# A change to a kernel

A Trainium2 kernel in raw Bass. Each change is traced through the code before it is run; then its result is given, and at the end why.

## The inputs

From the reference program:

~~~python
D_MODEL = 1024
BATCH = 1
SEQ = 512
DEPTH = 1
N_META = 16
EPS = 1e-6
POOL_WINDOWS = (2, 4, 8, 16)
N_POOL_GROUPS = 4
D_POOL = D_MODEL // 2
POOL_GROUP = D_POOL // N_POOL_GROUPS
N_HEADS = 8
D_LAT = D_MODEL // 8
N_IDX_HEADS = 8
D_IDX = 32
INDEX_SCALE = (N_IDX_HEADS ** -0.5) * (D_IDX ** -0.5)
ATTN_SCALE = D_LAT ** -0.5
Q_BLOCK = 128
TOP_K_MAX = 256
D_CONV = D_MODEL // 2
CONV_WIDTH = 3
N_BRANCH = 3
D_FF = -(-8 * D_MODEL // (3 * 256)) * 256
SPLITS = (D_POOL, N_HEADS * D_LAT, D_LAT, N_IDX_HEADS * D_IDX, D_IDX,
          N_IDX_HEADS, D_CONV, D_CONV, D_CONV, N_BRANCH * D_MODEL)
N_IN = sum(SPLITS)
PLE_DIM = 256
HEAD_DIM = 64
FOX_HEADS = 8
SB_HEADS = 8
FOX_WIDTH = FOX_HEADS * HEAD_DIM
SB_WIDTH = SB_HEADS * HEAD_DIM
D_FF_2 = 2816
FORGET_BIAS_INIT = 2.0
IN_SIZES = (FOX_WIDTH, FOX_WIDTH, FOX_WIDTH, FOX_HEADS, SB_WIDTH, SB_WIDTH, SB_WIDTH, D_MODEL, D_MODEL)
IN_WIDTH = 3 * FOX_WIDTH + FOX_HEADS + 3 * SB_WIDTH + 2 * D_MODEL
def setup_inputs(seed=0):
    out = dict(first_inputs(seed))
    for name, value in second_inputs(seed + 1).items():
        if name != "x":
            out[name + "_2"] = value
    return out
def setup_inputs(seed=0):
    import zlib
    import numpy as np
    out = dict(_drawn_inputs(seed))
    spreads = {}
    factors = {'b_gate': 8.0,
     'kv_norm_g': 3.856,
     'ffn1_norm_2': 2.801,
     'forget_bias_2': 45.992,
     'q_norm_2': 8.0,
     'k_norm_2': 8.0,
     'ffn2_norm_2': 3.363,
     'ple_norm_2': 54.576}
    for name, (base, spread) in spreads.items():
        noise = np.random.default_rng([zlib.crc32(name.encode()), seed]).standard_normal(out[name].shape)
        drawn = base * np.exp(spread * noise) if base else spread * noise
        out[name] = __import__('jax').numpy.asarray(drawn.astype(out[name].dtype))
    for name, factor in factors.items():
        out[name] = (out[name] * factor).astype(out[name].dtype)
    return out
~~~

## The kernel

This version passes the check below. Parts that the changes do not touch are left out, as marked.

~~~python
from contextlib import ExitStack
import concourse.bass as bass
from concourse import mybir
F32 = mybir.dt.float32
F32R = mybir.dt.float32r
ACT = mybir.ActivationFunctionType
ALU = mybir.AluOpType
AX = mybir.AxisListType
P = 128
D = 1024
DK = D // P
T = 512
META = 16
TM = T + META
HALF = TM // 2
QB = T // P
CH = 2048
CW = CH // DK
EPS = 1e-6
HEADS = 8
D_LAT = 128
ATTN_SCALE = D_LAT ** -0.5
D_IDX = 32
INDEX_SCALE = HEADS ** -0.5 * D_IDX ** -0.5
TOP_K = T // 4
D_FF = 2816
FK = D_FF // P
# ... lines 28 to 34 stand in the diff
O_U, O_Q, O_C, O_QI, O_KI, O_CB, O_CC, O_CU, O_G = 0, 512, 1536, 1664, 1920, 1960, 2472, 2984, 3496
KW = D_IDX + HEADS
S_FQ, S_FK, S_FV, S_FL, S_SQ, S_SK, S_SV, S_GF, S_GS = 0, 512, 1024, 1536, 1544, 2056, 2568, 3080, 4104
C_LAT, C_QI, C_Q, C_U, C_CC, C_CU, C_CB, C_AC, C_GB, C_WB, C_O = 0, 1, 2, 6, 8, 10, 12, 14, 26, 30, 34
C_F = (38, 72, 135)
C_D = (60, 94, 157)
C_FQ, C_FK, C_FL, C_FV, C_SQ, C_SK, C_SV, C_GF, C_GS, C_MX, C_O2 = 106, 108, 110, 111, 113, 115, 117, 119, 123, 127, 131
C_PG, C_PP, N_CHUNKS = 169, 173, 174
V_N1, V_N2, V_FIN, V_F1, V_MX, V_F2, V_PL, V_BG, V_PS, V_CW, V_KV, V_QN, V_KN, V_ROWS, V_FP = (
    0, 8, 16, 24, 32, 40, 48, 56, 80, 84, 96, 97, 98, 99, 99)
SB_STEPS, _n = [], 0
# ... lines 46 to 50 left out
SCORES = [(q, h, k0, min(k0 + w, META + P * (q + 1)))
# ... lines 52 to 59 left out
def build(nc, I, out):
    with ExitStack() as ctx:
        def sb(name, shape, dt=F32):
            return ctx.enter_context(nc.sbuf_tensor(name, shape, dt))
        def sem(name):
            return ctx.enter_context(nc.semaphore(name))
        hT = sb("hT", [P, DK, TM])
        xh = sb("xh", [P, DK, TM], F32R)
        xl = sb("xl", [P, DK, TM], F32R)
        raw = sb("raw", [P, 2, CH])
        whi = sb("whi", [P, 2, CH], F32R)
        wlo = sb("wlo", [P, 2, CH], F32R)
# ... lines 72 to 77 stand in the diff
        identr = sb("identr", [P, P], F32R)
        ones = sb("ones", [P, P])
        onesblk = sb("onesblk", [P, P])
        causal = sb("causal", [P, P])
        causalr = sb("causalr", [P, P], F32R)
        strict = sb("strict", [P, P])
        strictr = sb("strictr", [P, P], F32R)
        eps = sb("eps", [P, 1])
        wi = sb("wi", [P, QB, HEADS])
        nmx = sb("nmx", [P, QB * HEADS])
        den = sb("den", [P, QB * HEADS])
        rden = sb("rden", [P, QB * HEADS])
# ... lines 90 to 96 stand in the diff
            n = 1
            for s in shape[1:]:
                n *= s
            assert off + n <= arena_cols, name
            return nc.alloc_sbuf_tensor_at(name, shape, dt, offset=start + 4 * off)
# ... lines 102 to 141 left out
        qF = at("qF", 0, [P, 4, T])
        kF = at("kF", 2048, [P, 4, T])
        qS = at("qS", 4096, [P, 4, T])
        kS = at("kS", 6144, [P, 4, T])
        yfh = at("yfh", 0, [P, 4, T], F32R)
# ... lines 147 to 165 stand in the diff
        sg = at("sg", 0, [P, DK, T])
        pTh = at("pTh", 4096, [P, 2, T], F32R)
        pTl = at("pTl", 5120, [P, 2, T], F32R)
        pt = at("pt", 6144, [P, QB, 256])
        ptT = at("ptT", 7168, [P, 2, T])
        ot = at("ot", 8192, [P, QB, D])
        ps = ctx.enter_context(nc.psum_tensor("ps", [P, 8, 512], F32))
        raw_in = [sem("raw_in0"), sem("raw_in1")]
        raw_taken = sem("raw_taken")
        w_hi = sem("w_hi")
        w_lo = sem("w_lo")
        tile_done = sem("tile_done")
        acc_free = sem("acc_free")
        consts, ones_done = sem("consts"), sem("ones_done")
        x_in, vec_in, misc_in = sem("x_in"), sem("vec_in"), sem("misc_in")
        x_turned, x_copied, vec_turned, vec_done = sem("x_turned"), sem("x_copied"), sem("vec_turned"), sem("vec_done")
        sq_done, ssum_done, xh_done, x_split = sem("sq_done"), sem("ssum_done"), sem("xh_done"), sem("x_split")
        ss_done, rt_done, rs_done = sem("ss_done"), sem("rt_done"), sem("rs_done")
        dve_seq = sem("dve_seq")
        act_seq = sem("act_seq")
        ks_hi, ks_lo, qi_hi, qst_hi, qst_lo, wi_turned, wi_done = (
            sem("ks_hi"), sem("ks_lo"), sem("qi_hi"), sem("qst_hi"), sem("qst_lo"), sem("wi_turned"), sem("wi_done"))
        s_ready, relu_done, score_acc = sem("s_ready"), sem("relu_done"), sem("score_acc")
        csq_done, css_done, crt_done, c_done, c_turned, ctok_done = (
            sem("csq_done"), sem("css_done"), sem("crt_done"), sem("c_done"), sem("c_turned"), sem("ctok_done"))
        pooled_done, mix_done, ah_done, a_split = sem("pooled_done"), sem("mix_done"), sem("ah_done"), sem("a_split")
        co_done, coh_done, co_split = sem("co_done"), sem("coh_done"), sem("co_split")
        sig_done, mul_done, m_done, mh_done, m_split = (
            sem("sig_done"), sem("mul_done"), sem("m_done"), sem("mh_done"), sem("m_split"))
        silu_done, h_done, h_hi, h_split = sem("silu_done"), sem("h_done"), sem("h_hi"), sem("h_split")
        xn_done, gain_done = sem("xn_done"), sem("gain_done")
# ... lines 197 to 213 stand in the diff
            if c == C_FL:
                return DK * HEADS
            for d in C_D:
                if d <= c < d + 12 and (c - d) % 3 == 2:
                    return DOWN_K[2] * CW
            return CH
        def raw_level(c, per, i):
# ... lines 221 to 226 stand in the diff
        block = ctx.enter_context(nc.Block())
        @block.sync
        def _(sp):
            def slot(c, k, w):
                return raw[:, c % 2, 0:k * w].rearrange("p (k n) -> p k n", k=k)
            def load(c, parts, per=0, i=None):
                if c >= 2:
                    sp.wait_ge(w_lo, lin(c - 1, per, i))
# ... lines 235 to 237 left out
            def square(c, w, at_col, per=0, i=None):
                s = slot(c, DK, CW)
                sel = slice(at_col, at_col + CW) if isinstance(at_col, int) else bass.ds(sp.snap(at_col), CW)
                load(c, [(s[:, 0:4], w[:, 0:4, sel]), (s[:, 4:8], w[:, 4:8, sel])], per, i)
            def two(c, wa, wb, at_col, per, i):
                s = slot(c, DK, CW)
                sel = bass.ds(sp.snap(at_col), CW)
                load(c, [(s[:, 0:4], wa[:, :, sel]), (s[:, 4:8], wb[:, :, sel])], per, i)
            def ffn(f, gate, up, down):
                with sp.Fori(0, FK // 2) as i:
                    for j in range(2):
                        c = C_F[f] + j
                        s = slot(c, DK, CW)
                        sel = bass.ds(sp.snap(i * CW + P * j), P)
                        load(c, [(s[:, :, 0:P], gate[:, :, sel]), (s[:, :, P:CW], up[:, :, sel])], 2, i)
                with sp.Fori(0, 2) as i:
                    for j in range(2):
                        sel = bass.ds(sp.snap(i * (2 * CW) + j * CW), CW)
# ... lines 256 to 325 left out
        def _(pool):
# ... lines 327 to 333 left out
            pool.affine_select(out=causal[:], in_=causal[:], compare_op=ALU.is_ge, fill=NEG, base=0, **tri).then_inc(consts, 1)
            pool.affine_select(out=strict[:], in_=strict[:], compare_op=ALU.is_ge, fill=NEG, base=-1, **tri).then_inc(consts, 1)
            for z, o in enumerate((0, HEAD_DIM)):
                pool.wait_ge(consts, 7 + z)
                pool.memset(onesblk[o:o + HEAD_DIM, o:o + HEAD_DIM], 1.0).then_inc(consts, 1)
            def low(c, per=0, i=None):
                n = n_cols(c)
                pool.wait_ge(w_hi, lin(c + 1, per, i))
                pool.tensor_tensor(wlo[:, c % 2, 0:n], raw[:, c % 2, 0:n], whi[:, c % 2, 0:n].bitcast(F32),
                                   ALU.subtract).then_inc(w_lo, 1)
            def run(c0, c1, body):
                with pool.Fori(0, (c1 - c0) // body) as i:
                    for j in range(body):
                        low(c0 + j, body, i)
            pool.wait_ge(consts, 9)
            low(C_LAT)
            low(C_QI)
            run(C_Q, C_D[0], 2)
            run(C_D[0], C_F[1], 6)
            run(C_F[1], C_D[1], 2)
            run(C_D[1], C_FQ, 6)
# ... lines 355 to 368 stand in the diff
        @block.tensor
        def _(pe):
            def passes(o, s, w_of, xhi, xlo, first, last):
                pe.matmul(o, w_of(whi), xhi, start=first, stop=False)
# ... lines 373 to 375 left out
                if t == 0:
                    pe.wait_ge(x_split, DK * X + k + 1)
            def chunk(c, hi, lo, per=0, i=None, X=None, full=(False, False), widths=(P, P), between=None, steps=None, ready=None):
# ... lines 379 to 385 stand in the diff
                    b, m, o0 = bank(c, t), widths[t], sum(widths[:t])
                    for k in range(DK):
                        if X is not None:
                            x_ready(X, k, t)
                        if ready is not None and t == 0:
                            pe.wait_ge(m_split, ready + k + 1)
                        w_of = lambda wt: wt[:, s, w * k + o0:w * k + o0 + m]
                        if full[t]:
                            for z in range(2):
                                cs = slice(HALF * z, HALF * z + HALF)
                                mm = passes(ps[0:m, b + z, 0:HALF], s, w_of, hi[:, k, cs], lo[:, k, cs], k == 0, k == DK - 1)
                        else:
                            cs = slice(0, T) if hi.shape[2] == T else slice(META, TM)
                            mm = passes(ps[0:m, b, :], s, w_of, hi[:, k, cs], lo[:, k, cs], k == 0, k == DK - 1)
                        if k == DK - 1:
                            mm.then_inc(tile_done, 1)
# ... lines 402 to 405 left out
            THIRDS = (2, 5, DK - 1)
            def norm_sums(S, c):
                pe.wait_ge(ssum_done, 9 * (S + 1))
                if S == 0:
                    for z in range(2):
                        mm = pe.matmul(ps[:, 5 + 2 * z, 0:HALF], ones[:], ssum[:, HALF * z:HALF * z + HALF], start=True, stop=True)
                else:
                    mm = pe.matmul(ps[:, bank(c + 1, 0) + 1, :], ones[:], ssum[:, META:TM], start=True, stop=True)
                if S == 2:
                    pe.wait_ge(ssum2_done, 9)
                    mm = pe.matmul(ps[:, bank(c + 1, 1) + 1, :], ones[:], ssum2, start=True, stop=True)
                mm.then_inc(ss_done, 1)
            def pair(c, hi_a, lo_a, hi_b, lo_b, per, i):
                s = c % 2
                pe.wait_ge(w_lo, lin(c + 1, per, i))
                for t in range(2):
                    pe.wait_ge(acc_free, lin(2 * (c - 2) + t + 1, 2 * per, i))
                    for z, (h, l) in enumerate(((hi_a, lo_a), (hi_b, lo_b))):
                        for k in range(4):
                            o = CW * (4 * z + k) + P * t
                            mm = passes(ps[:, bank(c, t) + z, :], s, lambda wt: wt[:, s, o:o + P],
# ... lines 427 to 484 left out
                def run(t, k):
                    n = DK * (2 * j + t - 1) + k
                    if n == 0:
                        pe.wait_ge(qst_hi, 8)
                        pe.wait_ge(qst_lo, 4)
                        pe.wait_ge(ks_hi, 2)
                        pe.wait_ge(ks_lo, 1)
                        pe.wait_ge(wi_done, 1)
                        pe.wait_ge(crt_done, 1)
                    if 0 <= n < len(SCORES):
                        score(n)
# ... lines 496 to 523 left out
            def attention(A, read, scores, key_tiles, value_piece, bank_left, extra=0):
                def qk(n):
                    if n >= 2:
                        pe.wait_ge(A[read], n - 1)
                    scores(n).then_inc(A["lg_ready"], 1)
                def step(n):
                    if n + 2 < QB * HEADS:
                        qk(n + 2)
                    h, q = divmod(n, QB)
                    if 1 <= n <= QB * HEADS:
                        pe.wait_ge(A["pt_copy_a"], n)
                        if extra:
                            pe.wait_ge(A["pt_copy_d"], n)
                    if h >= 1:
                        if q == 0:
                            bank_left(h - 1)
                        value_piece(h - 1, q).then_inc(A["pv_ready"], 1)
                    if n < QB * HEADS:
                        pe.wait_ge(A["p_ready"], n + 1)
                        key_tiles(n, q).then_inc(A["pt_ready"], 1)
                return qk, step
            A = att["dsa"]
            def dsa_scores(n):
# ... lines 547 to 549 left out
                mm = pe.matmul(ps[:, b, 0:min(w, 512)], qT[:, h, P * q:P * q + P], cT[:, 0:min(w, 512)], start=True, stop=True)
                if w > 512:
                    mm = pe.matmul(ps[:, b + 1, 0:w - 512], qT[:, h, P * q:P * q + P], cT[:, 512:w], start=True, stop=True)
# ... lines 553 to 566 left out
            qk, step = attention(A, "mx_done", dsa_scores, dsa_turn, dsa_piece, dsa_split, extra=1)
# ... lines 568 to 570 left out
            for j in range(4):
                def run(t, k):
                    n = DSA_STEPS.get(2 * DK * j + DK * t + k)
                    if n == 0:
                        pe.wait_ge(acc_free, 2 * C_GB)
                    if n is not None:
                        step(n)
# ... lines 578 to 596 left out
            for q in range(QB):
                mm = pe.transpose(ps[:, 1, P * q:P * q + P], rs[:, META + P * q:META + P * q + P], ident[:])
            mm.then_inc(rtok_turned, 1)
# ... lines 600 to 602 left out
                chunk(c, xh, xl)
                head_sums(n)
                head_sums(n + 1)
            def tokens(c, steps=None):
# ... lines 607 to 613 stand in the diff
                        for k in range(DK):
                            th, tl = (x[:, k, META + P * q:META + P * q + P] for x in (xh, xl))
                            ch, clo = (wt[:, s, CW * k:CW * k + CW] for wt in (whi, wlo))
                            pe.matmul(o, th, ch, start=k == 0, stop=False)
                            pe.matmul(o, th, clo, start=False, stop=False)
                            mm = pe.matmul(o, tl, ch, start=False, stop=k == DK - 1)
                            if z and k == DK - 1:
                                mm.then_inc(tile_done, 1)
                            if steps and (z, k) in ((0, 4), (1, 2), (1, DK - 1)):
                                steps(t, THIRDS[((0, 4), (1, 2), (1, DK - 1)).index((z, k))])
            pe.wait_ge(w_lo, C_FL + 1)
            pe.wait_ge(acc_free, 2 * (C_FL - 2) + 1)
            for k in range(DK):
                mm = passes(ps[0:HEADS, bank(C_FL, 0), :], 0, lambda wt: wt[:, C_FL % 2, HEADS * k:HEADS * k + HEADS],
                            xh[:, k, META:TM], xl[:, k, META:TM], k == 0, k == DK - 1)
            mm.then_inc(tile_done, 2)
            tokens(C_FV)
            head_sums(6)
            head_sums(7)
            tokens(C_FV + 1)
            F = att["fox"]
            def row(h):
# ... lines 636 to 649 stand in the diff
                return mm
            def value_piece(v):
                def piece(h, j):
                    o, r = ps[row(h):row(h) + HEAD_DIM, 7, :], row(h)
                    return pe.matmul(o[:, P * j:T], v[:, j, HEAD_DIM * h:HEAD_DIM * h + HEAD_DIM],
                                     fpT[h % 2][:, j, P * j:T], start=j == 0, stop=j == QB - 1)
                return piece
            def pair_split(A):
                def wait(h):
# ... lines 659 to 676 stand in the diff
                    tokens(c, steps=run)
# ... lines 678 to 695 stand in the diff
                        for n in SB_STEPS[6 * j + 3 * t + THIRDS.index(k)]:
                            step(n)
                chunk(C_GF + j, xh, xl, steps=run)
            pe.wait_ge(B["y_split"], 4)
# ... lines 700 to 710 left out
            for j in range(2):
                for q in range(QB):
                    mm = pe.transpose(ps[:, 1 + 2 * j, P * q:P * q + P], pt[:, q, P * j:P * j + P], ident[:])
                mm.then_inc(p_turned, 1)
# ... lines 715 to 719 left out
            def turn_back(n):
# ... lines 721 to 723 left out
                for q in range(QB):
                    mm = pe.transpose(ps[:, 2 * (n % 4), P * q:P * q + P], hT[:, n, META + P * q:META + P * q + P], ident[:])
                mm.then_inc(o_turned, 1)
            for n in range(DK):
                if n >= 4:
                    pe.wait_ge(acc_free, 2 * C_PP + n - 3)
                for k in range(2):
                    o = D * k + P * n
                    mm = passes(ps[:, 2 * (n % 4) + 1, :], 0, lambda wt: wt[:, C_PP % 2, o:o + P],
# ... lines 733 to 739 left out
        def _(act):
# ... lines 741 to 895 left out
            def copy_turned(A, n, bank_no, turned, heads_kept):
                h, q = divmod(n, QB)
                act.wait_ge(A["pt_ready"], n + 1)
                if heads_kept == 2 and h >= 2:
                    act.wait_ge(A["pv_ready"], QB * (h - 1))
                if heads_kept == 1 and h >= 1:
                    act.wait_ge(A["pv_ready"], n - QB + 1)
                act.activation(turned[:, 0:q + 1, P * q:P * q + P],
                               ps[:, bank_no, 0:P * (q + 1)].rearrange("p (j t) -> p j t", j=q + 1),
                               ACT.Copy).then_inc(A["pt_copy_a"], 1)
            A = att["dsa"]
# ... lines 907 to 945 left out
            def head_root(n):
                act.wait_ge(hq_ss, n + 1)
                act.activation(rtq[:, n % 4, :], ps[:, 5 + 2 * (n % 2), :], ACT.Sqrt, bias=eps[:],
                               scale=1.0 / HEAD_DIM).then_inc(hq_rt, 1)
            def head_square(n, c):
                act.wait_ge(acc_free, 2 * c + n % 2 + 1)
                if n >= 4:
                    act.wait_ge(hq_out, n - 3)
                act.activation(rtq[:, n % 4, :], qs[:, n % 4, :], ACT.Square).then_inc(hq_done, 1)
            for n0, c in ((0, C_FQ), (2, C_FQ + 1), (4, C_FK), (6, C_FK + 1)):
                high(c + 2)
                head_square(n0, c)
                head_square(n0 + 1, c)
# ... lines 959 to 966 stand in the diff
            act.activation(ft[:], fz[:], ACT.Abs).then_inc(act_seq, 1)
            act.wait_ge(act_seq, 1)
            act.activation(ft[:], ft[:], ACT.Exp, scale=-1.0).then_inc(act_seq, 1)
            act.wait_ge(act_seq, 2)
# ... lines 971 to 982 stand in the diff
                    act.wait_ge(F["pt_ready"], n - UNITS + 1)
                act.wait_ge(F["lg_ready"], n + 1)
                probabilities(F, n, ps[:, 2 * (n % 2) + 1, 0:w], pu[:, n % UNITS, 0:w])
            def pair_high(A, hi, n):
                if n % (2 * QB) == QB - 1 and n >= QB:
# ... lines 988 to 1006 stand in the diff
                act.activation(t, t, ACT.Exp).then_inc(act_seq, 1)
                act.wait_ge(act_seq, 3 + n)
                act.activation(t, t, ACT.Ln, bias=ones[:, 0:1]).then_inc(sp_done, 1)
            def sb_unit(n):
                t = pu[:, n % UNITS, 0:P * (n % QB + 1)]
                act.wait_ge(B["lg_read"], n + 1)
                act.activation(t, t, ACT.Exp).then_inc(B["p_ready"], 1)
            def sb_step(n):
                pair_high(B, ysh, n)
                if n < QB * HEADS:
                    copy_turned(B, n, 5, fpT[n // QB % 2], 2)
                if n + 2 < QB * HEADS:
# ... lines 1019 to 1024 stand in the diff
            for j in range(8):
                for third in range(6):
                    for n in SB_STEPS[6 * j + third]:
                        sb_step(n)
                high(C_GF + j + 2)
            act.preload_act_table_set("sigmoid_and_others")
            act.wait_ge(acc_free, 2 * C_MX)
# ... lines 1032 to 1061 left out
        def _(dve):
# ... lines 1063 to 1067 left out
            def stt(o, a, s, b, op0, op1):
                return dve.scalar_tensor_tensor(o, a, s, b, op0, op1)
# ... lines 1070 to 1308 left out
            def normalise(A, n, probs):
                dve.wait_ge(A["exp_done"], n + 1)
                link(dve.reciprocal(rden[:, n:n + 1], den[:, n:n + 1]))
                dve.tensor_scalar(probs, probs, rden[:, n:n + 1], None, ALU.mult).then_inc(A["p_ready"], 1)
            A = att["dsa"]
# ... lines 1314 to 1326 left out
                dve.tensor_copy(pT[0:META, QB, P * q:P * q + P], ps[0:META, 6, 0:P]).then_inc(A["pt_copy_d"], 1)
# ... lines 1328 to 1378 left out
            for n0, c in ((0, C_FQ), (2, C_FQ + 1), (4, C_FK), (6, C_FK + 1)):
                if n0 == 2:
                    dve.wait_ge(rtok_turned, 1)
                    dve.tensor_copy(rtok[:], ps[:, 1, :].rearrange("p (q t) -> p q t", q=QB)[:, :, 0]).then_inc(rtok_done, 1)
# ... lines 1383 to 1387 left out
            def tokens_half(v, c, j, t):
                done(c, t)
                for z in range(2):
                    q = 2 * t + z
                    ins = dve.tensor_scalar(v[:, q, CW * j:CW * j + CW], ps[:, bank(c, t), CW * z:CW * z + CW],
                                            rtok[:, q:q + 1], None, ALU.mult)
                ins.then_inc(acc_free, 1)
            def tokens(v, c, j):
                for t in range(2):
                    tokens_half(v, c, j, t)
            dve.wait_ge(tile_done, 2 * C_FL + 2)
            dve.wait_ge(misc_in, 32)
            dve.tensor_tensor(fz[:], ps[0:HEADS, bank(C_FL, 0), :], rsx[0:HEADS], ALU.mult).then_inc(acc_free, 2)
            dve.wait_ge(acc_free, 2 * C_FL + 2)
            dve.tensor_scalar(fz[:], fz[:], fbias[:, 0:1], None, ALU.add).then_inc(fz_done, 1)
# ... lines 1403 to 1424 stand in the diff
                    dve.wait_ge(A["hi_done"], h // 2 + 1)
# ... lines 1426 to 1434 stand in the diff
                    stt(qS[:, 2 * (c - C_SQ) + t, :], ps[:, bank(c, t), :], HEAD_DIM ** -0.5, rsx,
                        ALU.mult, ALU.mult).then_inc(acc_free, 1)
                elif c < C_SV:
# ... lines 1438 to 1445 stand in the diff
                        sb_projection(C_SQ + j, third // 3)
                    fox_step(6 * j + third)
            B = att["sb"]
            def capped(n):
                w = P * (n % QB + 1)
                dve.wait_ge(B["lg_ready"], n + 1)
                if n >= UNITS:
                    dve.wait_ge(B["pt_ready"], n - UNITS + 1)
                dve.tensor_scalar(pu[:, n % UNITS, 0:w], ps[:, 2 * (n % 2) + 1, 0:w], Z_TOP, None, ALU.min).then_inc(z_capped, 1)
            def sb_unit(n):
# ... lines 1456 to 1460 left out
                dve.tensor_tensor(R, z, R, ALU.subtract).then_inc(B["lg_read"], 1)
# ... lines 1462 to 1477 left out
            with dve.Fori(0, 2) as i:
                for q in range(2):
                    c = C_MX + q
                    for t in range(2):
# ... lines 1482 to 1490 left out
                        dve.tensor_tensor(g, g, g2, ALU.add).then_inc(m_done, 1)
# ... lines 1492 to 1495 left out
            for j in range(4):
                for t in range(2):
                    scaled(sg[:, 2 * j + t, :], C_PG + j, t)
                if j == 1:
                    for k in range(2):
                        dve.wait_ge(ph_done, k + 1)
                        dve.tensor_tensor(pTl[:, k, :], ptT[:, k, :], pTh[:, k, :].bitcast(F32), ALU.subtract).then_inc(p_split, 1)
            for n in range(DK):
                dve.wait_ge(tile_done, 2 * C_PP + n + 1)
                dve.wait_ge(sig_done, 40 + n + 1)
                g, x = sg[:, n, :], hT[:, n, META:TM]
                dve.tensor_tensor(g, g, ps[:, 2 * (n % 4) + 1, :], ALU.mult).then_inc(acc_free, 1)
                dve.wait_ge(acc_free, 2 * C_PP + n + 1)
                dve.tensor_tensor(x, x, g, ALU.add).then_inc(o_done, 1)
def kernel(**inputs):
# ... lines 1511 to 1517 stand in the diff
        arrays[f"in_{name}"] = a
        args[name] = nc.dram_tensor(f"in_{name}", a.shape, mybir.dt.from_np(a.dtype), kind="ExternalInput").ap()
    o = nc.dram_tensor("out_0", (1, T, D), F32, kind="ExternalOutput").ap()
# ... lines 1521 to 1523 left out
~~~

## The check

Each version is built for the chip and then run in the instruction-level simulator with its race detector on. The run must end, and the outputs must be finite and agree with the reference within bounds. A version can fail by a data race, a semaphore race, a deadlock, NaN or inf, wrong values, a read of memory that it has not written, or a refusal by the build. The simulator fills memory that was never written with NaN and refuses most reads of bytes that still belong to an earlier tile.

## Change 1, to the kernel above

~~~diff
--- before.py
+++ after.py
@@ -28,7 +28,6 @@
 HEAD_DIM = 64
 DOWN_K = (8, 8, 6)
 NEG = -1.0e30
-SEL_LO = 32
 UNITS = 4
 Z_TOP = 60.0
 TAKEN = -3.0e38
@@ -72,6 +71,7 @@
         rs = sb("rs", [P, TM])
         rt = sb("rt", [P, TM])
         sq = sb("sq", [P, TM])
+        ssum_start = (nc.sbuf_base + 31) // 32 * 32
         ssum = sb("ssum", [P, TM])
         vec = sb("vec", [P, V_ROWS + DK])
         ident = sb("ident", [P, P])
@@ -90,7 +90,8 @@
         m8 = sb("m8", [P, 8])
         rtok = sb("rtok", [P, QB])
         fbias = sb("fbias", [8, 1])
-        arena_cols = 24816
+        arena_cols = 28160
+        pad = sb("pad", [P, (-((nc.sbuf_base + 31) // 32 * 32) % 256 + 28) // 4])
         start = (nc.sbuf_base + 31) // 32 * 32
         arena = sb("arena", [P, arena_cols])
         def at(name, off, shape, dt=F32):
@@ -147,19 +148,28 @@
         yfl = at("yfl", 2048, [P, 4, T], F32R)
         ysh = at("ysh", 4096, [P, 4, T], F32R)
         ysl = at("ysl", 6144, [P, 4, T], F32R)
-        vF = at("vF", 8192, [P, QB, T])
-        sel = at("sel", 10240, [P, HEADS, P])
-        selr = at("selr", 11264, [P, HEADS, P], F32R)
-        fz = at("fz", 12288, [8, T])
-        ft = at("ft", 12800, [8, T])
-        fF = at("fF", 13312, [P, T])
-        fFs = at("fFs", 13824, [P, T], F32R)
-        fone = at("fone", 14336, [8, T])
-        qs = at("qs", 14848, [P, 4, T])
+        vF = at("vF", 8192, [P, QB, HEADS, P], F32R)
+        qt1 = [at(f"qt1{z}", 12288 + 2048 * z, [P, T], F32R) for z in range(2)]
+        qt2 = [at(f"qt2{z}", 12800 + 2048 * z, [P, T], F32R) for z in range(2)]
+        kt1 = [at(f"kt1{z}", 13312 + 2048 * z, [P, T], F32R) for z in range(2)]
+        kt2 = [at(f"kt2{z}", 13824 + 2048 * z, [P, T], F32R) for z in range(2)]
+        vS = at("vS", 16384, [P, QB, T])
+        qs = at("qs", 18432, [P, 4, T])
+        fpTh = at("fpTh", 18432, [P, QB, T], F32R)
+        fpTl = at("fpTl", 20480, [P, QB, T], F32R)
+        fpT = [at("fpT0", 18432, [P, QB, T]), at("fpT1", 20480, [P, QB, T])]
         rtq = at("rtq", 22528, [P, 4, T])
-        vS = at("vS", 16384, [P, QB, T])
         pu = at("pu", 22528, [P, UNITS, T])
-        fpT = [at("fpT0", 18432, [P, QB, T]), at("fpT1", 20480, [P, QB, T])]
+        sel = at("sel", 24576, [P, HEADS, P])
+        fz = at("fz", 25600, [8, T])
+        ft = at("ft", 26112, [8, T])
+        fF = at("fF", 26624, [8, T])
+        fFs = at("fFs", 27136, [8, T], F32R)
+        fone = at("fone", 27648, [8, T])
+        sq1 = [at(f"sq1{z}", 25600 + 1536 * z, [P, T], F32R) for z in range(2)]
+        sk1 = [at(f"sk1{z}", 26112 + 1536 * z, [P, T], F32R) for z in range(2)]
+        sk2 = [at("sk20", 26624, [P, T], F32R), nc.alloc_sbuf_tensor_at("sk21", [P, T], F32R, offset=ssum_start)]
+        ysum, yhalf = rt[:, 0:T], sq[:, 0:T]
         gates = at("gates", 8192, [P, 2 * DK, T])
         m2h = at("m2h", 16384, [P, DK, T], F32R)
         m2l = at("m2l", 20480, [P, DK, T], F32R)
@@ -197,17 +207,18 @@
         sq2_done, ssum2_done, ms2_done, rt2_done = sem("sq2_done"), sem("ssum2_done"), sem("ms2_done"), sem("rt2_done")
         att = {k: {n: sem(f"{k}_{n}") for n in (
             "lg_ready", "mx_done", "lg_read", "exp_done", "p_ready", "pt_ready", "pt_copy_a", "pt_copy_d", "pv_ready", "hi_done",
-            "y_split")} for k in ("dsa", "fox", "sb")}
+            "y_split", "st_hi", "st_lo", "o_half", "y_sum")} for k in ("dsa", "fox", "sb")}
         hq_done, hq_ss, hq_rt, hq_out = sem("hq_done"), sem("hq_ss"), sem("hq_rt"), sem("hq_out")
         rtok_turned, rtok_done = sem("rtok_turned"), sem("rtok_done")
-        fz_done, ft_done, f_done, f_hi, f_lo, sel_done = (
-            sem("fz_done"), sem("ft_done"), sem("f_done"), sem("f_hi"), sem("f_lo"), sem("sel_done"))
+        fz_done, ft_done, f_done, f_hi, f_rows, f_lo = (
+            sem("fz_done"), sem("ft_done"), sem("f_done"), sem("f_hi"), sem("f_rows"), sem("f_lo"))
+        v_hi, st_zero = sem("v_hi"), sem("st_zero")
         z_capped, sp_done = sem("z_capped"), sem("sp_done")
         p_in, p_turned, p_copied, ph_done, p_split = (
             sem("p_in"), sem("p_turned"), sem("p_copied"), sem("ph_done"), sem("p_split"))
         o_done, o_turned, o_copied, o_out = sem("o_done"), sem("o_turned"), sem("o_copied"), sem("o_out")
         def bank(c, t):
-            return 2 * t if isinstance(c, int) and C_GB <= c < C_WB else 4 * (c % 2) + 2 * t
+            return 2 * t if isinstance(c, int) and (C_GB <= c < C_WB or C_SQ <= c < C_MX) else 4 * (c % 2) + 2 * t
         def n_cols(c):
             if c == C_LAT:
                 return DK * (P + KW)
@@ -221,6 +232,16 @@
             return lin(32 * (c // 2 + 1), 16 * per, i)
         def score_bank(n):
             return 2 * (n % 4) + 1
+        def turn_bank(n):
+            return 5 - n % 2
+        def out_bank(h):
+            return 7 - h % 2
+        def near(h):
+            return slice(HEAD_DIM * (h % 2), HEAD_DIM * (h % 2) + HEAD_DIM)
+        def far(h):
+            return slice(HEAD_DIM * (1 - h % 2), HEAD_DIM * (1 - h % 2) + HEAD_DIM)
+        def stacked_at(n):
+            return (n + 6) // QB if n % QB == 2 and n + 6 < QB * HEADS else None
         kin = "(k p) n -> p k n"
         w1 = I["w_in"][0].rearrange(kin, p=P)
         w2 = I["w_in_2"][0].rearrange(kin, p=P)
@@ -355,14 +376,55 @@
             run(C_FQ, C_FL, 2)
             pool.wait_ge(tile_done, 2 * C_FQ)
             pool.memset(sel[:], 0.0).then_inc(consts, 1)
-            pool.memset(fF[:], 0.0).then_inc(consts, 1)
             pool.memset(fone[:], 1.0).then_inc(consts, 1)
-            for z, first in enumerate((0, SEL_LO)):
-                pool.wait_ge(consts, 12 + z)
+            for z in range(2):
+                pool.wait_ge(consts, 11 + z)
+                pool.memset(kt2[z][far(z), :].bitcast(F32), 0.0).then_inc(consts, 1)
+            for z, first in enumerate((0, 32, 64, 96)):
+                pool.wait_ge(consts, 13 + z)
                 pool.affine_select(out=sel[:], in_=sel[:], compare_op=ALU.not_equal, fill=1.0, base=-first,
                                    pattern=[[-1, HEADS], [0, P]], channel_multiplier=1).then_inc(consts, 1)
             low(C_FL)
-            run(C_FV, C_D[2], 2)
+            low(C_FV)
+            low(C_FV + 1)
+            def stack_low(A, h, q, k, q1, k1, k2, chunks):
+                z, r = h % 2, near(h)
+                pool.wait_ge(w_lo, chunks)
+                pool.wait_ge(A["st_hi"], 3 * h + 2)
+                pool.tensor_tensor(q1[z][far(h), :], q[r, h // 2, :], q1[z][r, :].bitcast(F32), ALU.subtract).then_inc(A["st_lo"], 1)
+                pool.tensor_tensor(k2[z][r, :], k[r, h // 2, :], k1[z][r, :].bitcast(F32), ALU.subtract).then_inc(A["st_lo"], 1)
+                pool.wait_ge(A["st_lo"], 2 * h + 2)
+            F = att["fox"]
+            stack_low(F, 0, qF, kF, qt1, kt1, kt2, C_FV + 2)
+            stack_low(F, 1, qF, kF, qt1, kt1, kt2, C_FV + 2)
+            pool.wait_ge(f_lo, 2)
+            for z in range(2):
+                pool.memset(sk2[z][far(z), :].bitcast(F32), 0.0).then_inc(st_zero, 1)
+            pool.wait_ge(st_zero, 2)
+            low(C_SQ)
+            def fox_pair(i):
+                pool.wait_ge(F["hi_done"], i + 1)
+                pool.tensor_tensor(yfl[:, i, :], ysum, yfh[:, i, :].bitcast(F32), ALU.subtract).then_inc(F["y_split"], 1)
+                pool.wait_ge(F["y_split"], i + 1)
+            for j in range(6):
+                low(C_SQ + j + 1)
+                for n in range(6 * j, 6 * j + 6):
+                    if n % (2 * QB) == QB and n > QB:
+                        fox_pair(n // (2 * QB) - 1)
+                    if stacked_at(n) is not None:
+                        stack_low(F, stacked_at(n), qF, kF, qt1, kt1, kt2, C_SQ + j + 2)
+            B = att["sb"]
+            stack_low(B, 0, qS, kS, sq1, sk1, sk2, C_GF + 1)
+            stack_low(B, 1, qS, kS, sq1, sk1, sk2, C_GF + 1)
+            fox_pair(3)
+            for j in range(8):
+                if j < 7:
+                    low(C_GF + j + 1)
+                for third in range(6):
+                    for n in SB_STEPS[6 * j + third]:
+                        if stacked_at(n) is not None:
+                            stack_low(B, stacked_at(n), qS, kS, sq1, sk1, sk2, C_GF + j + 2)
+            run(C_MX, C_D[2], 2)
             run(C_D[2], C_PG, 6)
             run(C_PG, C_PP, 2)
             low(C_PP)
@@ -379,7 +441,7 @@
                 s, w = c % 2, sum(widths)
                 pe.wait_ge(w_lo, lin(c + 1, per, i))
                 for t in range(2):
-                    if C_GB < c < C_WB:
+                    if C_GB < c < C_WB or C_SQ <= c < C_MX:
                         pe.wait_ge(acc_free, 2 * (c - 1) + t + 1)
                     elif c >= 2:
                         pe.wait_ge(acc_free, lin(2 * (c - 2) + t + 1, 2 * per, i))
@@ -607,7 +669,7 @@
                 s = c % 2
                 pe.wait_ge(w_lo, c + 1)
                 for t in range(2):
-                    pe.wait_ge(acc_free, 2 * (c - 2) + t + 1)
+                    pe.wait_ge(acc_free, 2 * (c - (1 if c >= C_SQ else 2)) + t + 1)
                     for z in range(2):
                         q = 2 * t + z
                         o = ps[:, bank(c, t), CW * z:CW * z + CW]
@@ -636,14 +698,41 @@
                 return HEAD_DIM * (h % 2)
             def fox_scores(n):
                 h, q = divmod(n, QB)
-                w, r = P * (q + 1), row(h)
+                w, z = P * (q + 1), h % 2
                 b = 2 * (n % 2) + 1
-                if n % (2 * QB) == 0:
-                    pe.wait_ge(hq_out, 5 + h // 2)
-                pe.matmul(ps[:, b, 0:w], qF[r:r + HEAD_DIM, h // 2, P * q:P * q + P], kF[r:r + HEAD_DIM, h // 2, 0:w],
-                          start=True, stop=False, skip_group_check=True)
-                pe.matmul(ps[:, b, 0:w], selr[:, h, :], fFs[:, 0:w], start=False, stop=False, skip_group_check=True)
+                if q == 0:
+                    pe.wait_ge(F["st_hi"], 3 * h + 3)
+                    pe.wait_ge(F["st_lo"], 2 * h + 2)
+                pe.matmul(ps[:, b, 0:w], qt1[z][:, P * q:P * q + P], kt1[z][:, 0:w], start=True, stop=False, skip_group_check=True)
+                pe.matmul(ps[:, b, 0:w], qt2[z][:, P * q:P * q + P], kt2[z][:, 0:w], start=False, stop=False, skip_group_check=True)
                 return pe.matmul(ps[:, b, P * q:w], identr[:], causalr[:], start=False, stop=True, skip_group_check=True)
+            def fox_qk(n):
+                if n >= 2:
+                    pe.wait_ge(F["exp_done"], n - 1)
+                fox_scores(n).then_inc(F["lg_ready"], 1)
+            def fox_piece(h, j):
+                o = ps[:, out_bank(h), P * j:T]
+                if j == 0:
+                    pe.wait_ge(F["pt_copy_a"], QB * (h + 1))
+                    pe.wait_ge(F["pt_copy_d"], QB * (h + 1))
+                    if h >= 2:
+                        pe.wait_ge(F["y_sum"], h - 1)
+                pe.matmul(o, vF[:, j, h, :], fpTh[:, j, P * j:T], start=j == 0, stop=False)
+                pe.matmul(o, vF[:, j, h, :], fpTl[:, j, P * j:T], start=False, stop=j == QB - 1).then_inc(F["pv_ready"], 1)
+            def fox_step(n):
+                h, q = divmod(n, QB)
+                if n + 2 < QB * HEADS:
+                    fox_qk(n + 2)
+                if n < QB * HEADS:
+                    if n >= 2:
+                        pe.wait_ge(F["pt_copy_a"], n - 1)
+                        pe.wait_ge(F["pt_copy_d"], n - 1)
+                    pe.wait_ge(F["p_ready"], n + 1)
+                    for j in range(q + 1):
+                        mm = pe.transpose(ps[:, turn_bank(n), P * j:P * j + P], pu[:, n % UNITS, P * j:P * j + P], ident[:])
+                    mm.then_inc(F["pt_ready"], 1)
+                if h >= 1:
+                    fox_piece(h - 1, q)
             def turn(n, q):
                 for j in range(q + 1):
                     mm = pe.transpose(ps[:, 5, P * j:P * j + P], pu[:, n % UNITS, P * j:P * j + P], ident[:])
@@ -659,18 +748,16 @@
                     if h % 2 == 0 and h:
                         pe.wait_ge(A["y_split"], h // 2)
                 return wait
-            qk, step = attention(F, "exp_done", fox_scores, turn, value_piece(vF), pair_split(F))
             pe.wait_ge(hq_rt, 8)
-            pe.wait_ge(f_lo, 1)
-            pe.wait_ge(sel_done, 1)
-            pe.wait_ge(rtok_done, 1)
-            qk(0)
-            qk(1)
+            pe.wait_ge(f_rows, 2)
+            pe.wait_ge(f_lo, 2)
+            fox_qk(0)
+            fox_qk(1)
             for j in range(6):
                 c = C_SQ + j
                 def run(t, k):
                     if k in THIRDS:
-                        step(6 * j + 3 * t + THIRDS.index(k))
+                        fox_step(6 * j + 3 * t + THIRDS.index(k))
                 if c < C_SV:
                     chunk(c, xh, xl, steps=run)
                 else:
@@ -678,18 +765,21 @@
             B = att["sb"]
             def sb_scores(n):
                 h, q = divmod(n, QB)
-                w, r = P * (q + 1), row(h)
+                w, z = P * (q + 1), h % 2
                 b = 2 * (n % 2) + 1
-                pe.matmul(ps[:, b, 0:w], qS[r:r + HEAD_DIM, h // 2, P * q:P * q + P],
-                          kS[r:r + HEAD_DIM, h // 2, 0:w], start=True, stop=False, skip_group_check=True)
+                if q == 0:
+                    pe.wait_ge(B["st_hi"], 3 * h + 3)
+                    pe.wait_ge(B["st_lo"], 2 * h + 2)
+                pe.matmul(ps[:, b, 0:w], sq1[z][:, P * q:P * q + P], sk1[z][:, 0:w], start=True, stop=False, skip_group_check=True)
+                pe.matmul(ps[:, b, 0:w], sq1[z][:, P * q:P * q + P], sk2[z][:, 0:w], start=False, stop=False, skip_group_check=True)
                 return pe.matmul(ps[:, b, P * q:w], identr[:], strictr[:], start=False, stop=True, skip_group_check=True)
             qk, step = attention(B, "lg_read", sb_scores, turn, value_piece(vS), pair_split(B))
-            pe.wait_ge(acc_free, 2 * C_SV)
+            pe.wait_ge(st_zero, 2)
             pe.wait_ge(F["exp_done"], QB * HEADS)
             qk(0)
             qk(1)
             pe.wait_ge(acc_free, 2 * C_GF)
-            pe.wait_ge(F["y_split"], 4)
+            pe.wait_ge(F["y_sum"], HEADS)
             for j in range(8):
                 def run(t, k):
                     if k in THIRDS:
@@ -959,8 +1049,6 @@
                 if n0:
                     head_root(n0 - 2)
                     head_root(n0 - 1)
-            act.wait_ge(consts, 14)
-            act.activation(selr[:], sel[:], ACT.Copy).then_inc(sel_done, 1)
             high(C_FL + 2)
             act.preload_act_table_set("natural_log_exp_and_others")
             act.wait_ge(fz_done, 1)
@@ -971,12 +1059,41 @@
             act.activation(ft[:], ft[:], ACT.Ln, bias=ones[0:HEADS, 0:1]).then_inc(ft_done, 1)
             act.wait_ge(f_done, 1)
             act.activation(fFs[:], fF[:], ACT.Copy).then_inc(f_hi, 1)
+            act.wait_ge(consts, 17)
+            for z in range(2):
+                act.activation(kt2[z][far(z).start:far(z).start + HEADS, :], fF[:], ACT.Copy).then_inc(f_rows, 1)
+            def values_high(c, j):
+                for t in range(2):
+                    act.wait_ge(tile_done, 2 * c + t + 1)
+                    for z in range(2):
+                        q = 2 * t + z
+                        ins = act.activation(vF[:, q, 4 * j:4 * j + 4, 0:HEAD_DIM],
+                                             ps[:, bank(c, t), CW * z:CW * z + CW].rearrange("p (h d) -> p h d", h=4),
+                                             ACT.Copy, scale=rtok[:, q:q + 1])
+                    ins.then_inc(v_hi, 1)
+            def stack_high(A, h, q, k, q1, k1, q2=None):
+                z, r = h % 2, near(h)
+                if h >= 2:
+                    act.wait_ge(A["lg_ready"], QB * (h - 1))
+                act.activation(q1[z][r, :], q[r, h // 2, :], ACT.Copy).then_inc(A["st_hi"], 1)
+                act.activation(k1[z][r, :], k[r, h // 2, :], ACT.Copy).then_inc(A["st_hi"], 1)
+                if q2 is not None:
+                    act.activation(q2[z][r, :], q[r, h // 2, :], ACT.Copy)
+                    act.activation(q2[z][far(h), :].rearrange("p (q t) -> p q t", q=QB),
+                                   sel[far(h), h:h + 1, :].to_broadcast([HEAD_DIM, QB, P]), ACT.Copy)
+                act.activation(k1[z][far(h), :], k[r, h // 2, :], ACT.Copy).then_inc(A["st_hi"], 1)
+            F = att["fox"]
+            act.wait_ge(hq_out, 5)
+            stack_high(F, 0, qF, kF, qt1, kt1, qt2)
+            stack_high(F, 1, qF, kF, qt1, kt1, qt2)
+            act.wait_ge(rtok_done, 1)
+            values_high(C_FV, 0)
             high(C_FV + 2)
             head_root(6)
             head_root(7)
             act.preload_act_table_set("natural_log_exp_and_others")
+            values_high(C_FV + 1, 1)
             high(C_FV + 3)
-            F = att["fox"]
             def fox_unit(n):
                 w = P * (n % QB + 1)
                 if n >= UNITS:
@@ -988,19 +1105,37 @@
                     h = n // QB - 1
                     act.wait_ge(A["pv_ready"], QB * (h + 1))
                     act.activation(hi[:, h // 2, :], ps[:, 7, :], ACT.Copy).then_inc(A["hi_done"], 1)
+            def fox_pair(i):
+                act.wait_ge(F["y_sum"], 2 * i + 2)
+                act.activation(yfh[:, i, :], ysum, ACT.Copy).then_inc(F["hi_done"], 1)
             def fox_step(n):
-                pair_high(F, yfh, n)
+                h, q = divmod(n, QB)
                 if n < QB * HEADS:
-                    copy_turned(F, n, 5, fpT[n // QB % 2], 2)
+                    copy_turned(F, n, turn_bank(n), fpTh, 1)
                 if n + 2 < QB * HEADS:
                     fox_unit(n + 2)
+                if n % (2 * QB) == QB and n > QB:
+                    fox_pair(n // (2 * QB) - 1)
+                if q == QB - 1 and h >= 1:
+                    act.wait_ge(F["pv_ready"], QB * h)
+                    if h >= 2:
+                        act.wait_ge(F["y_sum"], h - 1)
+                    act.activation(yhalf[0:HEAD_DIM, :], ps[HEAD_DIM:P, out_bank(h - 1), :], ACT.Copy).then_inc(F["o_half"], 1)
+                if stacked_at(n) is not None:
+                    stack_high(F, stacked_at(n), qF, kF, qt1, kt1, qt2)
             fox_unit(0)
             fox_unit(1)
+            B = att["sb"]
             for j in range(6):
                 for third in range(6):
                     fox_step(6 * j + third)
+                    if j == 5 and third == 0:
+                        act.wait_ge(acc_free, 2 * C_SV)
+                        act.wait_ge(f_lo, 2)
+                        stack_high(B, 0, qS, kS, sq1, sk1)
+                        stack_high(B, 1, qS, kS, sq1, sk1)
                 high(C_SQ + j + 2)
-            B = att["sb"]
+            fox_pair(3)
             def softplus(n):
                 t = pu[:, n % UNITS, 0:P * (n % QB + 1)]
                 act.wait_ge(z_capped, n + 1)
@@ -1019,6 +1154,8 @@
                     softplus(n + 2)
                 if n + 1 < QB * HEADS:
                     sb_unit(n + 1)
+                if stacked_at(n) is not None:
+                    stack_high(B, stacked_at(n), qS, kS, sq1, sk1)
             softplus(0)
             sb_unit(0)
             softplus(1)
@@ -1403,22 +1540,45 @@
             dve.wait_ge(ft_done, 1)
             dve.wait_ge(fz_done, 1)
             link(stt(fz[:], fz[:], 0.0, ft[:], ALU.min, ALU.subtract))
-            dve.wait_ge(consts, 14)
-            dve.tensor_tensor_scan(fF[0:HEADS, :], fone[:], fz[:], 0.0, ALU.mult, ALU.add).then_inc(f_done, 1)
+            dve.wait_ge(consts, 13)
+            dve.tensor_tensor_scan(fF[:], fone[:], fz[:], 0.0, ALU.mult, ALU.add).then_inc(f_done, 1)
             dve.wait_ge(f_done, 1)
             dve.wait_ge(f_hi, 1)
-            dve.tensor_tensor(fFs[SEL_LO:SEL_LO + HEADS, :], fF[0:HEADS, :], fFs[0:HEADS, :].bitcast(F32), ALU.subtract).then_inc(f_lo, 1)
+            for z in range(2):
+                r = far(z).start + 32
+                dve.tensor_tensor(kt2[z][r:r + HEADS, :], fF[:], fFs[:].bitcast(F32), ALU.subtract).then_inc(f_lo, 1)
             dve.wait_ge(rtok_done, 1)
-            tokens(vF, C_FV, 0)
+            def values_low(c, j):
+                for t in range(2):
+                    dve.wait_ge(v_hi, 2 * j + t + 1)
+                    for z in range(2):
+                        q = 2 * t + z
+                        hs = slice(4 * j, 4 * j + 4)
+                        ins = stt(vF[:, q, hs, HEAD_DIM:P], ps[:, bank(c, t), CW * z:CW * z + CW].rearrange("p (h d) -> p h d", h=4),
+                                  rtok[:, q:q + 1], vF[:, q, hs, 0:HEAD_DIM].bitcast(F32), ALU.mult, ALU.subtract)
+                    ins.then_inc(acc_free, 1)
+            values_low(C_FV, 0)
             head_normed(6)
             head_normed(7)
-            tokens(vF, C_FV + 1, 1)
+            values_low(C_FV + 1, 1)
             F = att["fox"]
-            def fox_unit(n):
+            def fox_least(n):
                 w = P * (n % QB + 1)
                 dve.wait_ge(F["lg_ready"], n + 1)
                 dve.tensor_reduce(nmx[:, n:n + 1], ps[:, 2 * (n % 2) + 1, 0:w], AX.X, ALU.min).then_inc(F["mx_done"], 1)
-                normalise(F, n, pu[:, n % UNITS, 0:w])
+            def fox_share(n):
+                normalise(F, n, pu[:, n % UNITS, 0:P * (n % QB + 1)])
+            def fox_low(n):
+                q = n % QB
+                hi, lo = (x[:, 0:q + 1, P * q:P * q + P] for x in (fpTh, fpTl))
+                dve.wait_ge(F["pt_copy_a"], n + 1)
+                dve.tensor_tensor(lo, ps[:, turn_bank(n), 0:P * (q + 1)].rearrange("p (j t) -> p j t", j=q + 1), hi.bitcast(F32),
+                                  ALU.subtract).then_inc(F["pt_copy_d"], 1)
+            def fox_sum(h):
+                dve.wait_ge(F["o_half"], h + 1)
+                if h % 2 == 0 and h:
+                    dve.wait_ge(F["y_split"], h // 2)
+                dve.tensor_tensor(ysum[near(h), :], ps[0:HEAD_DIM, out_bank(h), :], yhalf[0:HEAD_DIM, :], ALU.add).then_inc(F["y_sum"], 1)
             def pair_low(A, hi_part, lo_part, n):
                 if n % (2 * QB) == QB - 1 and n >= QB:
                     h = n // QB - 1
@@ -1426,9 +1586,14 @@
                     dve.tensor_tensor(lo_part[:, h // 2, :], ps[:, 7, :], hi_part[:, h // 2, :].bitcast(F32),
                                       ALU.subtract).then_inc(A["y_split"], 1)
             def fox_step(n):
-                pair_low(F, yfh, yfl, n)
                 if n + 2 < QB * HEADS:
-                    fox_unit(n + 2)
+                    fox_least(n + 2)
+                if n < QB * HEADS:
+                    fox_low(n)
+                if n + 2 < QB * HEADS:
+                    fox_share(n + 2)
+                if n % QB == QB - 1 and n >= QB:
+                    fox_sum(n // QB - 1)
             def sb_projection(c, t):
                 if c < C_SK:
                     done(c, t)
@@ -1438,8 +1603,9 @@
                     scaled(kS[:, 2 * (c - C_SK) + t, :], c, t)
                 else:
                     tokens_half(vS, c, c - C_SV, t)
-            fox_unit(0)
-            fox_unit(1)
+            for n in range(2):
+                fox_least(n)
+                fox_share(n)
             for j in range(6):
                 for third in range(6):
                     if third % 3 == 2:
@@ -1511,7 +1677,7 @@
     import numpy as np
     from concourse import bacc
     from concourse.bass_utils import run_bass_kernel_spmd
-    nc = bacc.Bacc("TRN2", target_bir_lowering=False, num_devices=1)
+    nc = bacc.Bacc("TRN2", target_bir_lowering=False, num_devices=1, dynamic_dma_scratch_size=1024)
     arrays, args = {}, {}
     for name, value in inputs.items():
         a = np.ascontiguousarray(value)
~~~

### Trace

1. Hunks in order.
 - Constants: `SEL_LO` goes.
 - `ssum_start` records the offset of `ssum`. `arena_cols` becomes 28160 and `pad` is added.
 - Map: `vF` becomes `[P,QB,HEADS,P]` F32R. New `qt1/qt2/kt1/kt2`, `fpTh/fpTl`, `sq1/sk1/sk2`, `ysum` in `rt`, `yhalf` in `sq`; `sel`, `fz`, `ft`, `fF`, `fFs`, `fone` and `qs` move.
 - Semaphores: `st_hi`, `st_lo`, `o_half`, `y_sum`, `f_rows`, `v_hi`, `st_zero`. `bank` gives 0 and 2 for C_SQ..C_MX-1.
 - Helpers: `turn_bank`, `out_bank`, `near`, `far`, `stacked_at`.
 - Pool: more memsets and selects, `stack_low`, `fox_pair`, unrolled `low` calls.
 - PE: `acc_free` distance 1, stacked scores, new fox step, changed waits.
 - ACT: `f_rows`, `values_high`, `stack_high`, `fox_pair`, `o_half`.
 - DVE: `f_lo` twice, `values_low`, `fox_low`, `fox_sum`.
 - Build: DMA scratch of 1024.

2. Space. `hT/xh/xl` take 3 x 16896 = 50688. `raw/whi/wlo` take 49152, giving 99840. Four TM rows take 8448, giving 108288. `vec` (about 448), eight 512-byte squares and the small tiles bring about 113500. The arena takes 112640 and `pad` at most 252, so about 226400. The active partition is 229376 bytes; less 1024 of scratch it is 228352. The old total, 113500 + 99264, fitted 208 KiB only narrowly, so unseen tiles are few. It fits by about 2 KB. Whether the left-out lines issue Pool DMAs that need more scratch is not shown.

3. Map. `vF` 8192..12288; eight stacks 12288..16384; `vS` to 18432; `fpTh/fpTl` to 22528; `pu` to 24576; `sel` to 25600. `sq1` is at 25600 and 27136, `sk1` at 26112 and 27648, `sk20` at 26624, all ending by 28160.

4. Is `qs`/`rtq` still read when `fpTh`/`pu` are written? ACT's first `fpTh` write waits `pt_ready` 1, which needs `p_ready` 1 from DVE, after `head_normed(7)`. `pu` slots 0 and 1 overlay heads 4 and 5; DVE finishes these before the `fz` work that ACT met through `f_done`. Slots 2 and 3 come after `pt_ready` 1. Closed.

5. `consts`. 9, then `sel` 10, `fone` 11; the `kt2` memsets wait 11 and 12 and reach 13; four selects wait 13..16 and reach 17. DVE waits 13 before the scan, so `fone` and both memsets are done. ACT waits 17 before `f_rows` and any read of `sel`. Counts agree.

6. Score algebra, h=0: near 0..63, far 64..127. `qt1` holds q_hi and q_lo, `kt1` holds k_hi twice. `qt2` near is q_hi against `kt2` near k_lo. Far `sel` picks rows 64+h and 96+h, which hold F rounded and F minus rounded. For h=1 they are rows 0+h and 32+h. All partition starts are 0, 32, 64 or 96. The `sb` far half multiplies q_lo by the zeros of `sk2`. Correct.

7. Stacks. `stack_high` h=0,1 waits `hq_out` 5, so q tile 0 and k tile 0 exist. `stacked_at`: n=2 gives 2, n=6 gives 3, n=22 gives 7. For h=2 ACT waits `lg_ready` 4; PE issues qk(3) in step 1. Pool waits `st_hi` 8, PE waits 9 and 6 at qk(8), in step 6. Old readers of the far rows are covered through ACT's `lg_ready` wait. The last, h=7, waits `lg_ready` 24: qk(23) is in step 21. Closed.

8. Pool's `w_lo` waits. After `low(112)` `w_lo` is 113 = C_FV+2. In loop j, `low(C_SQ+j+1)` gives C_SQ+j+2. After j=5 it is 120 = C_GF+1. In the `sb` loop at j=7 no `low` runs, so `w_lo` is 127 while a stack there would wait 128. Would a stack fall there? Only n<=22 stacks, of steps 0..35 spread over 48 thirds; j=7 starts at third 42. `SB_STEPS` is left out, but an even spread places 22 near third 30. `run(C_MX, C_D[2], 2)` covers 30 chunks evenly.

9. PSUM. Projections 0/2, logits 1/3, turns 5/4, outputs 7/6. `C_FV` uses 4/6, released by `values_low` before `p_ready` 1. Chunk 113 shares 0/2 with 112 and waits `acc_free` 225 and 226, in `chunk`. Bank 1 once held the `rtok` transpose; PE's wait on `rtok_done` is gone, but `f_lo` 2 comes later in DVE's queue. C_MX (127) takes 4..7, C_MX+1 takes 0..3 after `acc_free` 253 and 254. No two users overlap.

10. Does the shorter `acc_free` distance deadlock? PE's `tile_done` for (c,0) precedes its step 6j+2. DVE releases that tile before its own step 6j+2, whose predecessors need only PE steps up to 6j+1. The tile 1 release similarly needs steps up to 6j+4. No cycle. The `sb` release order is partly left out.

11. Values. ACT writes `vF[...,0:64]` rounded and increments `v_hi`; DVE computes psum*rtok minus that and frees the bank. One PSUM input, legal. `fox_piece` puts v_hi*p in rows 0..63 and v_lo*p in 64..127, with both halves of p. PE's read follows `pt_copy_d` 4, behind `values_low` on DVE.

12. Single `fpTh`. Copy n=4 waits `pv_ready` 1; PE issues the turn of step 4, then piece(0,0), without needing that copy. Column block q is read by pieces j<=q, and the wait is n-3. n=31 waits 28. Turn n waits for copies up to n-2, the same bank. Good.

13. Fox output. Act at n=7 waits `pv_ready` 4, copies rows 64..127 to `yhalf`, `o_half` 1; DVE `fox_sum(0)` adds. Step 35 gives head 7. `fox_pair`: n=12, 20, 28 give i=0,1,2, with `y_sum` 2, 4, 6 reached at DVE steps 11, 19, 27; i=3 follows the loop. `fox_sum(2)` at 15 waits `y_split` 1, from Pool at n=12 after `low(116)`, whose `high(116)` ended ACT's j=1. No cycle. Bank 7 reuse at head 2 waits `y_sum` 1. `yfh[:,0]` overlays `qF[:,0]`, already stacked by both ACT and Pool.

14. PE's wait on F `y_split` 4 is removed; does the mix read `yfl[:,3]` unordered? Pool waits `y_split` 4 inside `fox_pair(3)` before `low(120)`, and PE needs `w_lo` 121 for that chunk. Ordered. Bank 7 reuse is held by `y_sum` 8.

15. `sb` stacks over `fz..fone`. ACT waits `f_lo` 2 and `acc_free` 2*C_SV, so `qS/kS` exist. `sk21` lies on `ssum`, whose norm sums precede `rs` and hence `fz`; Pool waits `f_lo` 2. PE waits `st_zero` 2.

16. Operands. The memsets of `kt2/sk2` write through `.bitcast(F32)` into tiles that matmuls read as F32R. The Trainium skill does not say whether a build check demands a rounding producer; zero is exact in value. Pool inputs start on one quadrant and touch no PSUM.

17. Forecast. No race, cycle or wrong product emerged. The remaining doubts are the F32R memset, the smaller scratch and the unseen `SB_STEPS`. The riskiest access is PE's read of `yfl[:,3]`, closed by PE's wait for `w_lo` 121, which `low(C_GF + 1)` gives after `fox_pair(3)`. A pass is expected.

Verdict before the run: it passes the check (chance of passing: 77 in 100).

### Result

The version passed the check. It also gave the right result on a Trainium2 chip.

## Why change 1 passed

A near version failed with a data race:

~~~text
RaceCondition: Serialization hazard (Pool instruction with Q7 core 4 reading SBUF partitions 64-79 then Pool instruction with Q7 core 0 reading SBUF partitions 64-79): the earlier instruction is Pool instruction #152 and engine Pool is only synchronized with Pool instructions through #151 when the current instruction issues; two Q7 cores both reading, or both writing, the same 16 SBUF partitions at the same time can corrupt data and hang the Pool engine (seen on trn2 hardware). Make the Pool engine wait for the earlier instruction's completion before it issues the current one.
Earlier instruction:
[cut]
~~~

From that version to this one:

~~~diff
--- before.py
+++ after.py
@@ -406,4 +406,5 @@
                 pool.wait_ge(F["hi_done"], i + 1)
                 pool.tensor_tensor(yfl[:, i, :], ysum, yfh[:, i, :].bitcast(F32), ALU.subtract).then_inc(F["y_split"], 1)
+                pool.wait_ge(F["y_split"], i + 1)
             for j in range(6):
                 low(C_SQ + j + 1)
~~~

The easiest place to break is Pool's own queue, in `fox_pair`. Its `tensor_tensor` on `ysum` and `yfh` starts at partition 0, so core 4 reads partitions 64-79. For odd heads `stack_low` reads `q[r, h // 2, :]` from partition 64, so core 0 reads 64-79. Pool meets this pairing at j=2: `fox_pair(0)` at n=12, then stack 5 at n=14. It recurs at j=3, with n=20 and stack 7 at n=22.

The line that keeps it right is `pool.wait_ge(F["y_split"], i + 1)` after the subtract. The near version lacks only that line. There `stack_low` still waited for `w_lo`, which covers the preceding `low`, and for ACT's `st_hi`, but for nothing that `fox_pair` increments. That fits the message: instruction #152 unsynchronised, Pool synchronised through #151. The message as printed does not name the code lines, so likely #152 is `fox_pair(0)` and the later one is stack 5's first subtract.

The rule comes from the message: two Q7 cores must not read, or both write, the same 16 partitions at once, so Pool must wait for completion. The Trainium skill adds that consecutive Pool instructions are no barrier between cores. Other shifts of start around a stack are covered: `low` before a stack by `pool.wait_ge(w_lo, chunks)`, and what follows a stack by `pool.wait_ge(A["st_lo"], 2 * h + 2)`.

The trace in hindsight. Steps 7, 10, 12, 13 and 14 carried the forecast, and their counts recompute. What is missing is the Q7 core check: step 13 uses `y_split` only as DVE's wait before `ysum` is written again, step 14 uses Pool's wait only to order `yfl` for PE, and step 16 says merely that "Pool inputs start on one quadrant". The change of start partition between `fox_pair` and an odd `stack_low` was never examined.

Step 8 rested on an assumed even spread of the left-out `SB_STEPS`, and step 10 on a partly left-out `sb` release order. The result settles those, together with the F32R memset of step 16 and the scratch and space doubt of step 2.

To carry over. When a change adds Pool instructions whose operands start at different partitions, check that Pool waits for the earlier one's completion wherever different Q7 cores would read, or both write, the same 16 partitions; a semaphore incremented only for other engines does not do this unless a chain of waits leads back to Pool.
